# A change to a kernel

A Trainium2 kernel in raw Bass. Each change is traced through the code before it is run; then its result is given, and at the end why.

## The inputs

From the reference program:

~~~python
D_MODEL = 1024
BATCH = 1
SEQ = 512
DEPTH = 2
GRID_W = 64
CTX_LEN = 256
HEAD_DIM = 64
N_HEADS_A = 8
N_KV_A = 2
N_HEADS_B = 8
N_KV_B = 2
BRANCH_WIDTH = 512
CONV_K = 3
WINDOW = 128
Q_BLOCK = 128
N_BRANCH = 3
N_EXPERTS = 16
EXPERT_HIDDEN = 1024
CAPACITY_FACTOR = 2
ROPE_BASE = 10000.0
EPS = 1e-6
NEG_INF = -1e30
KV_A = N_KV_A * HEAD_DIM
KV_B = N_KV_B * HEAD_DIM
KV_END = 2 * KV_A + 2 * KV_B
OFF_QA = KV_END
OFF_QB = OFF_QA + N_HEADS_A * HEAD_DIM
OFF_CONV = OFF_QB + N_HEADS_B * HEAD_DIM
OFF_GATE = OFF_CONV + 3 * BRANCH_WIDTH
PROJ_WIDTH = OFF_GATE + N_BRANCH * D_MODEL
DEPTH_2 = 1
A_HEADS = D_MODEL // (2 * HEAD_DIM)
A_KV_HEADS = max(1, A_HEADS // 4)
A_WINDOW = 128
B_HEADS = D_MODEL // (2 * HEAD_DIM)
B_PATTERNS = ((128, 1), (512, 4), (2048, 16))
BLOCK = 128
ROPE_THETA = 10000.0
NEG = -1e30
A_WIDTH = A_HEADS * HEAD_DIM
A_KV_WIDTH = A_KV_HEADS * HEAD_DIM
B_WIDTH = B_HEADS * HEAD_DIM
MIX_WIDTH = A_WIDTH + B_WIDTH
IN_WIDTH = sum(IN_SPLITS)
def setup_inputs(seed=0):
    out = dict(first_inputs(seed))
    for name, value in second_inputs(seed + 1).items():
        if name != "x":
            out[name + "_2"] = value
    return out
def setup_inputs(seed=0):
    import zlib
    import numpy as np
    out = dict(_drawn_inputs(seed))
    spreads = {}
    factors = {'ctx': 3.119,
     'g_mix': 4.549,
     'g_ffn': 5.887,
     'qg_a': 8.0,
     'kg_a': 8.0,
     'qg_b': 8.0,
     'kg_b': 8.0,
     'sink_b': 8.0,
     'norm_gain_2': 2.706,
     'q_norm_a_2': 8.0,
     'k_norm_a_2': 8.0,
     'sinks_a_2': 8.0,
     'q_norm_b_2': 8.0,
     'k_norm_b_2': 8.0}
    for name, (base, spread) in spreads.items():
        noise = np.random.default_rng([zlib.crc32(name.encode()), seed]).standard_normal(out[name].shape)
        drawn = base * np.exp(spread * noise) if base else spread * noise
        out[name] = __import__('jax').numpy.asarray(drawn.astype(out[name].dtype))
    for name, factor in factors.items():
        out[name] = (out[name] * factor).astype(out[name].dtype)
    return out
~~~

## The kernel

This version passes the check below. Parts that the changes do not touch are left out, as marked.

~~~python
from contextlib import ExitStack
import numpy as np
import concourse.bass as bass
from concourse import mybir
F32 = mybir.dt.float32
ALU = mybir.AluOpType
ACT = mybir.ActivationFunctionType
AX = mybir.AxisListType
P = 128
D = 1024
KD = D // P
NX, NC = 512, 256
NT = NX + NC
DEPTH = 2
HD = 64
# ... lines 16 to 20 left out
CX, CC = 2 * NX // E, 2 * NC // E
SCALE = HD ** -0.5
NEG = -1e30
CH = 256
RING = 6
MORE = 13
KV_END, OFF_QA, OFF_QB, OFF_CONV, OFF_GATE = 512, 512, 1024, 1536, 3072
# ... lines 28 to 34 stand in the diff
PROWS = (80, 92)
M_DIL, M_BAND, M_PREV, M_NEXT = 0, 4 * P, 2 * P, 4 * P
def constants():
    c = np.zeros((P, C_END), np.float32)
    c[:, C_ID:C_ID + P] = np.eye(P)
    for w in range(2):
# ... lines 41 to 51 stand in the diff
        dist = P * b + q - k
        count = ((dist >= 0) & (dist <= 128)) * 1 + ((dist >= 0) & (dist % 4 == 0)) + ((dist >= 0) & (dist % 16 == 0))
        c[:, C_MASK2 + M_DIL + n * P:C_MASK2 + M_DIL + (n + 1) * P] = np.where(
            count > 0, np.log(np.maximum(count, 1)) / SCALE, NEG)
    c[:, C_MASK2 + M_BAND:C_MASK2 + M_BAND + P] = np.where(k > q, 0, NEG)
    c[:, C_MASK2 + M_BAND + P:C_MASK2 + M_BAND + 2 * P] = np.where(k <= q, 0, NEG)
    c[:, C_MASK + M_PREV:C_MASK + M_PREV + P] = np.where(k >= q, 0, NEG)
    c[:, C_MASK + M_NEXT:C_MASK + M_NEXT + P] = np.where(k <= q, 0, NEG)
    c[:, C_IOTA:C_IOTA + NX] = np.arange(NX)
    n4 = HD // 4
    inv = np.float32(10000.0) ** (-np.arange(n4, dtype=np.float32) / np.float32(n4))
    t = np.arange(NX)
    ang = np.concatenate([(t // 64).astype(np.float32)[:, None] * inv, (t % 64).astype(np.float32)[:, None] * inv], 1)
    n2 = HD // 2
    inv2 = np.float32(10000.0) ** (-np.arange(n2, dtype=np.float32) / np.float32(n2))
# ... lines 67 to 75 stand in the diff
        self.sem, self.at = sem, {k: n + 1 for n, k in enumerate(keys)}
        assert len(self.at) == len(keys)
def program(nc, x, c, ctx_in, c_ctx, w_ada, b_ada, g_mix, g_ffn, w_in, qg_a, kg_a, qg_b, kg_b, sink_b, conv_w,
            w_branch, w_out, w_router, w_e_gate, w_e_up, w_e_down, norm_gain_2, w_in_2, q_norm_a_2, k_norm_a_2,
            sinks_a_2, q_norm_b_2, k_norm_b_2, w_out_2, consts, out):
    with ExitStack() as stack:
        def sb(name, shape):
            return stack.enter_context(nc.sbuf_tensor(name, shape, F32))
        def sem(name):
            return stack.enter_context(nc.semaphore(name))
        ps = stack.enter_context(nc.psum_tensor("ps", [P, 8 * 512], F32))
# ... lines 87 to 89 left out
        merged = sb("merged", [P, KD * NT])
# ... lines 91 to 94 left out
        con = sb("con", [P, C_HELD])
# ... lines 96 to 107 left out
        pr = sb("prob", [P, 4, NT])
# ... lines 109 to 125 left out
        half_rows = nc.dram_tensor("expert_sums_c", (2 * NC, D // 2), F32).ap()
        sums = {"x": nc.dram_tensor("expert_sums_x", (NX, D), F32).ap(), "c": half_rows.rearrange("(t h) f -> t (h f)", h=2)}
        clear = qbuf[:, 0:D]
        in_order = [nc.dram_tensor(f"expert_input_{w}", (D,), F32).ap() for w in ("shift", "scale")]
        apart = mod[:, 0, 0:2 * KD].rearrange("p (n k) -> p n k", n=2)
        sq, rs = sqrs[:, 0:NT], sqrs[:, NT:2 * NT]
        ident = con[:, C_ID:C_ID + P]
        prob, probT = pr[:, 0:2, :], pr[:, 2:4, :]
# ... lines 134 to 140 stand in the diff
            "p (b k a) (g t) -> p b k a g t", b=2, k=2, g=2)
        mrow = [sq[:, n * CH:(n + 1) * CH] for n in (1, 2)]
        mrow2 = sq[:, CH:3 * CH].rearrange("p (w f) -> p w f", w=2)
        macc = [[vbuf[:, 0:D], vbuf[:, D:2 * D]],
                [kbuf[:, 0:D], pr[:].rearrange("p k t -> p (k t)")[:, 0:D]]]
        ADA_GROUPS = [(m, g) for m in range(DEPTH) for g in range(6) if (m, g) >= (0, 2)]
        rden_t = rs[:, 0:4 * P].rearrange("p (k t) -> p k t", k=4)
        turned = [b[:].rearrange("p (b k a g t) -> p b k a g t", b=2, k=6, a=2, g=2) for b in (merged, hT)]
        h3 = hT[:].rearrange("p (k t) -> p k t", k=KD)
        m3 = merged[:].rearrange("p (k t) -> p k t", k=KD)
        tok = merged[:].rearrange("p (t d) -> p t d", t=6)
# ... lines 152 to 159 left out
        q2b = merged[:, 8 * NX:12 * NX].rearrange("p (k t) -> p k t", k=4)
        sg2 = merged[:, 0:8 * NX].rearrange("p (k t) -> p k t", k=8)
# ... lines 162 to 169 left out
        gathered = [[vbuf[:, 0:D], vbuf[:, D:2 * D], merged[:, 0:D]], [merged[:, 0:D], merged[:, D:2 * D]]]
        token_rows = [obuf[:].rearrange("p (t d) -> p t d", t=6), tok]
        back = [obuf[:, n * D:(n + 1) * D] for n in (3, 4, 5)] + [merged[:, n * D:(n + 1) * D] for n in (1, 2, 3)]
        def four(cols):
            return cols.rearrange("p (k t) -> p k t", k=4)
# ... lines 175 to 177 left out
        weight_sums = [four(b) for b in (kbuf[:, D:D + 512], vbuf[:, 2 * D:2 * D + 512], pr[:].rearrange("p k t -> p (k t)")[:, D:D + 512],
                                         rs[:, 0:512])]
        iota = con[:, C_IOTA:C_IOTA + NX]
        flat = pr[:].rearrange("p k t -> p (k t)")
        gaps = [kbuf[:, D:D + 512], vbuf[:, 2 * D:2 * D + 512], sqrs[:, D:D + 512], qbuf[:, D:D + 512]]
        early_places = [obuf[:, 4 * D:6 * D], obuf[:, 2 * D:4 * D], vbuf[:, 0:2 * D]]
        late_places = [gaps, merged[:, 4 * D:6 * D], merged[:, 2 * D:4 * D], flat[:, 0:2 * D], [flat[:, 2 * D:3 * D], sqrs[:, 0:D]]]
# ... lines 185 to 211 left out
        wrs = pr[:, 3, 0:2 * KD * E].rearrange("p (w k e) -> p w k e", w=2, k=KD)
        bcol = pr[0:E, 3, 256:258]
        diag = pr[0:E, 3, 288:288 + 2 * E].rearrange("p (w e) -> p w e", w=2)
        brep = pr[:, 3, 320:320 + 6 * E].rearrange("p (t e) -> p t e", t=6)
        rtok = lsum[:, 0, :]
        s_cond = sem("cond_loaded")
        s_ident, s_const, s_param, s_x, s_rope2, s_router, s_out = (sem(n) for n in (
# ... lines 219 to 230 left out
        def units_first(l, br):
            units = []
            streams = [("x", i) for i in range(NX // P)] + ([("c", i) for i in range(NC // P)] if l == 0 else [])
            for st, i in streams:
# ... lines 235 to 245 left out
                for g in range(4):
                    units.append(dict(br=br, q0=q0, t=q0 // P, g=g, heads=(g, 4 + g), kj=br,
                                      segs=segs, lo=lo, hi=hi, tiles=tiles, mask=mask, vcols=(0, HD)))
            return units
        def units_second(br):
            units = []
            for i in range(NX // P):
                a = max(0, i - 1) if br == 0 else 0
                n = (i - a + 1) * P
                for g in range(4):
                    heads = (g, 4 + g) if br == 0 else (2 * g, 2 * g + 1)
                    units.append(dict(br=br, q0=i * P, t=i, g=g, heads=heads, kj=0 if br == 0 else g, segs=[(0, n, a * P)],
                                      lo=0, hi=n, tiles=list(range(a, i + 1)),
                                      mask=M_BAND + 2 * P - n if br == 0 else M_DIL + 4 * P - n,
                                      vcols=(0, HD) if br == 0 else (P + heads[0] * HD, P + heads[1] * HD)))
# ... lines 261 to 266 left out
        def side_steps(l):
# ... lines 268 to 273 left out
            for m in range(4):
                for w in ("conv_c", "conv_x"):
                    for a in range(2 - l):
                        steps += [late + [("side", l, w, m, a, 0)]] + [[("side", l, w, m, a, q)] for q in range(1, (4, 2)[a])]
# ... lines 278 to 283 stand in the diff
            order, side = [], side_steps(l)
            for s in range(n + 2 + behind):
                p = s - behind
                banks = (len(units[p]["tiles"]) + 1) // 2 if 0 <= p < n else 0
                if s < n:
                    order.append(("S", l, s))
                if p % 4 == 3 and 3 <= p < n:
                    order.append(("Q", l, p // 4))
                if banks:
                    order.append(("T", l, p, 0))
                if side:
                    order += side.pop(0)
                if s < n:
                    order.append(("E", l, s))
                    if s % 4 == 3 and (l, units[s]["br"]) in SINK:
                        order.append(("K", l, s // 4))
                if banks > 1:
                    order.append(("T", l, p, 1))
                if p % 4 == 0 and p >= 4:
                    order.append(("R", l, p // 4 - 1))
                if p >= 2:
                    h, part = (p - 2) // 2, p % 2
                    if h < n // 2:
                        order.append(("V", l, h, part))
                        if part and h % 2:
                            order.append(("O", l, h // 2))
                if banks > 2:
                    order.append(("T", l, p, 2))
# ... lines 312 to 331 stand in the diff
            if l > 0:
                return jobs
            def long(j):
                return {"hsum": 0, "wsum": 0, "gate2": 2}.get(j[0], 1)
            assert not any(j[0] in SHORT for j in jobs)
            groups = [(m, g) for m in range(DEPTH) for g in range(6) if (m, g) >= (0, 2)]
            todo = [("acc",) + group + (q,) for group in groups for q in range(4)]
            count, passed, share = len(todo), 0, sum(map(long, jobs)) - 4
            order, due = [], []
            for j in jobs:
                order.append(j)
                passed += long(j)
                while due and due[0][0] <= passed:
                    order.append(due.pop(0)[1])
                while todo and (count - len(todo)) * share < passed * count:
                    k = todo.pop(0)
                    order.append(k)
                    if k[3] == 3:
                        due += [(passed + 2, ("rsum",) + k[1:3]), (passed + 3, ("adag",) + k[1:3])]
            assert not todo
            return order + [k for _, k in due]
        def tail_first():
# ... lines 354 to 372 left out
        def tail_second():
# ... lines 374 to 379 left out
        def plan_layer(l):
            first = [("qk", l, "ka"), ("qk", l, "kb")] + [("qk", l, f"{w}{j}") for w in ("qa", "qb") for j in range(4)]
            if l == 1:
                first = first[2:4] + first[0:2] + first[4:]
            first += [("v", l, 0), ("v", l, 1)]
# ... lines 385 to 387 left out
            dense = conv + [(w, l, br, d) for br in (2, 0, 1) if br not in in_pairs for d in range(KD) for w in ("gate", "branch")]
            if pairs:
                dense[3:3] = [("wsum",) + pairs[0]]
                dense[2:2] = [("hsum", l)]
            for at, p in enumerate(pairs):
                dense += [("gate2",) + p] + [("wsum",) + q for q in pairs[at + 1:at + 2]]
                dense += [("branch", l, p[1], 2 * p[2] + m) for m in range(2)]
# ... lines 395 to 401 stand in the diff
            first += [("qk", 2, f"kb{j}") for j in range(4)] + [("qk", 2, f"qb{j}") for j in range(4)]
            first += [("v", 2, 1), ("v", 2, 2)] + [("silg", 2, d) for d in range(4)]
            return pipelined(2, first) + attention_order(2) + [("wt", 2, m, t) for m in range(4) for t in range(NX // P)]
        SEVEN = ("p1", "p6", "p5", "p7", "p2", "p4", "p3")
# ... lines 406 to 411 left out
        def of(*kinds):
            return [j for j in every if j[0] in kinds]
        def event(name, keys):
            return Count(sem(name), keys)
        sq_ready = event("square_ready", [("n", 0, "mix", d) for d in range(KD)] + of("lg") + [("n", 2, "mix", d) for d in range(KD)])
# ... lines 417 to 419 left out
        xw_ready = event("mixed_in", of("wout"))
        rw_ready, diag_ready = event("router_scaled", of("rb")), event("router_bias_diag", of("rb"))
# ... lines 422 to 431 left out
        hs_of = {n: [j for j in PLAN[n] if j[0] == "hs"] for n in range(3)}
        rms_ready = event("root_ready", [("norm", 0, "mix")] + hs_of[0] + [("ss", 0, "x"), ("ss", 0, "c"), ("norm", 1, "mix", 0), ("norm", 1, "mix", NX)]
                          + hs_of[1] + [("ss", 1, "x"), ("norm", 2, "mix")] + hs_of[2])
        hs_number = {j: n for m in range(3) for n, j in enumerate(hs_of[m])}
# ... lines 436 to 441 stand in the diff
        oc_ready = event("conv_ready", of("conv_b"))
        s_ready = event("scores_copied", [j + (a,) for j in of("S") for a in range(2)])
        p_ready = event("exp_ready", [j + (a,) for j in of("E") for a in range(2)])
        sd_ready = event("sink_shifted", of("K"))
        sx_ready = event("sink_exp_ready", of("K"))
        rc_ready = event("row_sum_inverted", of("Q"))
        bank_jobs = [of("T", "R")[r::2] for r in range(2)]
# ... lines 449 to 451 left out
        pv_done = event("values_summed", of("V"))
        oT_ready = event("outT_ready", of("O"))
        PAIR_FIRST = {l: next((j[1:] for j in PLAN[l] if j[0] == "gate2"), None) for l in range(DEPTH)}
        before_pair = {}
        for l in range(DEPTH):
            dense_jobs = [j for j in PLAN[l] if j[0] in ("gate2", "branch")]
            last = [None, None]
            for j in dense_jobs:
                if j[0] == "gate2":
                    before_pair[j[1:]] = tuple(last)
                last["gate2 branch".split().index(j[0])] = j
        token_sums_ready, weight_sums_ready = event("token_sums_ready", of("hsum")), event("weight_sums_ready", of("wsum"))
        seven_full = event("seven_products_full", [j[1:] + (p,) for j in of("gate2") for p in SEVEN])
        first_product = event("first_product_copied", [j[1:] for j in of("gate2")])
        seven_added = event("seven_products_added", [j[1:] + (q,) for j in of("gate2") for q in ("u2", "u3", "22", "21", "12")])
        pair_sigmoid = event("gate_pair_sigmoid", [j[1:] + (q,) for j in of("gate2") for q in ("c", "11", "22", "21", "12")[j[1]:]])
        sig_ready = event("gate_sigmoid", of("gate", "silg"))
        gate_used = event("gate_used", of("branch", "silg"))
        ada_copied = event("modulation_copied", [j for j in of("adf") if j[3] == 3] + of("rsum"))
        ada_done = event("modulation_ready", of("adft", "adag"))
        acc_used = event("modulation_chunk_used", of("acc"))
# ... lines 473 to 477 left out
        tok_ready = event("tok_ready", of("tok"))
# ... lines 479 to 486 left out
        xt_ready, out_added = event("x_in_token_order", of("xt")), event("out_added", of("wt"))
        ROUNDS = E // QUAD
# ... lines 489 to 493 left out
        def first_pieces(i):
# ... lines 495 to 505 left out
            else:
                for n, u in enumerate((12, 13, 14, 17)):
                    put(u, ("back", i, 2 * n), ("back", i, 2 * n + 1))
                for n, u in enumerate((18, 19)):
# ... lines 510 to 640 left out
        def cols(w, lo, n):
# ... lines 642 to 646 left out
        def paired(w, lo, jj):
            hs = [2 * jj, 4 + 2 * jj, 2 * jj + 1, 5 + 2 * jj]
# ... lines 649 to 719 left out
        def chunk_dmas(key):
# ... lines 721 to 739 left out
            if name == "branch":
                if key[2] < 2:
                    return by_heads(w_branch[l, key[2]], n * CH, CH, 8)
                return [((slice(None), 8, slice(0, 4), slice(0, CH)), cols(w_branch[l, key[2]], n * CH, CH))]
# ... lines 744 to 751 left out
        for n, jobs in enumerate((FIRST + PLAN[0], PLAN[1], PLAN[2])):
# ... lines 753 to 764 left out
        def load_params(eng, l):
# ... lines 766 to 777 left out
            for n, g in enumerate((qg_a, kg_a, qg_b, kg_b)):
                for r in range(2):
                    param(prob[PQK + n:PQK + n + 1, l, r * HD:(r + 1) * HD], g[l:l + 1, :])
            param(sinks[:, l, :], sink_b[l].partition_broadcast(P))
            if l == 1:
                rows(PEXTRA, norm_gain_2[0])
                for n, g in enumerate((q_norm_a_2, k_norm_a_2, q_norm_b_2, k_norm_b_2)):
                    for r in range(2):
                        param(prob[PEXTRA + 8 + n:PEXTRA + 9 + n, 1, r * HD:(r + 1) * HD], g)
# ... lines 787 to 792 left out
        def qk_dest(l, name):
            if l < 2:
                return {"ka": k3[:, 0, :], "kb": k3[:, 1, :]}.get(name) if name[0] == "k" else o4[:, "ab".index(name[1]), int(name[2]), :]
            return {"ka": k2a, "qa": q2a, "kb": k2b, "qb": q2b}[name[:2]][:, int(name[2:] or 0), :]
        def gain_col(l, name):
            n = ("qa", "ka", "qb", "kb").index(name[:2])
            return pv[:, l, PQK + n:PQK + n + 1] if l < 2 else pv[:, 1, PEXTRA + 8 + n:PEXTRA + 9 + n]
        def attn_bufs(l, br):
            if l < 2:
# ... lines 802 to 809 stand in the diff
                return pr_second[:, 2 * (p % 3) + a, 0:u["hi"] - u["lo"]]
            return pr[:, 2 * (p % 2) + a, 0:u["hi"] - u["lo"]]
        def stats(tile, t, u, a):
            c = 2 * u["g"] + a
# ... lines 814 to 818 left out
        def turned_to(j):
            l, p, b = j[1:]
            n = min(2, len(UNITS[l][p]["tiles"]) - 2 * b)
            to = exps_of(l, p)[:, p // 2 % 2, 2 * b:2 * b + n, :, p % 2, :]
            at = TBANK[bank_of[j]]
            return to, ps[:, at:at + n * 256].rearrange("p (k a t) -> p k a t", k=n, a=2)
# ... lines 825 to 828 left out
        o_number = {j[1:]: n for n, j in enumerate(of("O"))}
        of_pair = {}
        for j in of("T"):
            of_pair.setdefault(j[1:3], []).append(j)
        @block.tensor
        def _(pe):
# ... lines 835 to 849 left out
            def begin(key, slot=None):
                if slot is None:
                    slot, turn[0] = turn[0], (turn[0] + 1) % 3
                if slot == 2 and in_banks[0]:
                    for r in range(2):
                        pe.wait_ge(tb_done[r].sem, bank_at[r])
                    in_banks[0] = False
                n = used[slot]
                used[slot] += 1
                job[key] = [slot, n, None]
                if n:
                    pe.wait_ge(free[slot], n)
                return BANK[slot]
            def part(mm, key):
                slot = job[key][0]
                parts[slot] += 1
                mm.then_inc(full[slot], 1)
                job[key][2] = parts[slot]
# ... lines 868 to 881 left out
            def need(ev, key):
                pe.wait_ge(ev.sem, ev.at[key])
# ... lines 884 to 939 left out
            def run(j):
# ... lines 941 to 1066 left out
                elif kind == "rb":
                    pe.wait_ge(s_router, 16 * (l + 1))
                    need(ada_done, ("adag", l, SH2 // 8))
                    b = begin(j)
# ... lines 1071 to 1073 left out
                elif kind == "rr":
                    need(diag_ready, ("rb", l))
                    b = begin(j)
# ... lines 1077 to 1079 left out
                elif kind == "lg":
                    d, st = j[2:]
                    slot = HEAD_SUMS if st == "x" else SIDE
                    if d == 0:
                        begin(("lg", l, st), slot)
# ... lines 1085 to 1087 left out
                    mm = pe.matmul(ps[0:E, BANK[slot]:BANK[slot] + e - a], wrs[:, "xc".index(st), d, :], xT[:, d, a:e],
# ... lines 1089 to 1091 left out
                elif kind == "ss":
                    t0, t1 = TILES_OF[j[2]]
                    need(acc_ready, j[1:])
                    b = begin(j)
# ... lines 1096 to 1099 left out
                elif kind == "lt":
                    t0, t1 = TILES_OF[j[2]]
                    need(lgT_ready, j[1:])
                    b = begin(j)
# ... lines 1104 to 1107 left out
                elif kind == "tok":
                    t = j[2]
                    b = begin(j, 2 if j == LAST_CTX else None)
# ... lines 1111 to 1113 left out
                elif kind == "affT":
                    t0, t1 = TILES_OF[j[2]]
                    b = begin(j, 0 if j[2] == "c" else None)
# ... lines 1117 to 1123 left out
                elif kind == "chosen":
                    need(picked, j[1:])
                    b = begin(j)
                    mm = spread_ranks(b, j[2])
                    part(mm, j)
                elif kind == "hs":
                    if j == hs_of[0][0]:
                        pe.wait_ge(s_const, 16)
                    need(qsq_ready, ("qk",) + j[1:])
                    b = begin(j, HEAD_SUMS)
                    for a, e in halves(width(*j[1:])):
# ... lines 1135 to 1145 stand in the diff
                    if first_of_branch(l, j[2]):
                        need(q_ready, last_rot(l, u["br"]))
                    b = [begin(j + (a,), a) for a in range(2)]
                    for n, (c0, w, k0) in enumerate(u["segs"]):
                        for a in range(2):
                            r = slice(a * HD, (a + 1) * HD)
# ... lines 1152 to 1155 left out
                elif kind == "T":
# ... lines 1157 to 1160 left out
                    for n, m in enumerate(range(2 * j[3], min(2 * j[3] + 2, len(u["tiles"])))):
# ... lines 1162 to 1171 left out
                elif kind == "V":
# ... lines 1173 to 1179 left out
                    if not late:
                        for r in range(2):
                            last = [t for t in bank_jobs[r] if t[0] == "T" and t[1] == l and t[2] // 2 == h]
                            if last:
                                need(tb_done[r], last[-1])
# ... lines 1185 to 1191 left out
                    for g, m, a in steps[cut:] if late else steps[:cut]:
                        r = slice(a * HD, (a + 1) * HD)
# ... lines 1194 to 1197 left out
                        mm = pe.matmul(out_, v(tiles[m], col), exp_, start=m == 0, stop=m == len(tiles) - 1,
                                       tile_position=(0, a * HD))
                    mm.then_inc(pv_done.sem, 1)
            def experts_first():
                for slot in (HEAD_SUMS, SIDE):
                    pe.wait_ge(free[slot], used[slot])
                def piece(p):
                    kind, i, n = p
                    at = FIRST_PIECES.index(p)
# ... lines 1207 to 1343 left out
            def experts_second():
# ... lines 1345 to 1399 left out
                for step in PAIR_STEPS:
# ... lines 1401 to 1418 left out
                    for j in range(2):
                        for h in range(2):
                            for e in range(2):
                                s0 = pair * P + e * CX
                                to = ps[e * CX:(e + 1) * CX, b + h * 512:b + (h + 1) * 512]
                                if own[e] == IN_XT:
                                    to = to.rearrange("p (h f) -> p h f", h=2)
                                mm = pe.matmul(to, lhs[:, k - 1 + j, s0:s0 + CX], second_weights(own[e], j, h),
# ... lines 1427 to 1432 left out
            pe.wait_ge(s_ident, 16)
            pe.wait_ge(s_cond, 32)
            b = begin(("cond", 0))
            part(pe.transpose(ps[:, b:b + 2 * KD], cond, ident[0:2 * KD, 0:2 * KD]), ("cond", 0))
            pe.wait_ge(s_x, 32)
            for d in range(KD):
                b = begin(("xT", d))
# ... lines 1440 to 1454 left out
        def _(sp):
            def load(n):
                slot = chunk_at[n][0]
                if chunk_prev[n] is not None:
                    done, value = chunk_end[chunk_prev[n]]
                    sp.wait_ge(done, value)
                if RING <= n - LOOPC[0] < RING + len(FIRST_PLACES):
                    done, value = chunk_end[LOOPC[0] - 1]
                    sp.wait_ge(done, value)
                    if slot == RING:
                        sp.wait_ge(rows_written[0, "x"], 64)
                        sp.wait_ge(rows_written[0, "c"], 32)
                elif second_first.get(slot) != n:
                    pass
                elif slot == IN_XT:
                    sp.wait_ge(hpre.sem, hpre.at[1, "mix", KD - 1, NX])
                elif slot == IN_KQ or slot == GAPS:
                    sp.wait_ge(acc_ready.sem, acc_ready.at[1, "x"])
                elif slot == MIDDLE - 1:
                    sp.wait_ge(xw_ready.sem, xw_ready.at["wout", 1, KD - 1, "x"])
                elif slot == MIDDLE:
                    sp.wait_ge(rows_written[1, "x"], 64)
                elif MIDDLE < slot <= SCRATCH:
                    sp.wait_ge(chosen_ready.sem, chosen_ready.at[1, "x"])
                    sp.wait_ge(rows_landed[1, "x"], 32)
                elif slot >= RING:
                    sp.wait_ge(gate_used.sem, gate_used.at["branch", 1, 1, KD - 1])
                for at, src in chunks[n]:
# ... lines 1483 to 1488 left out
                        dst = ring3(slot, k)[rows, ks, cs]
                    sp.dma_start(dst, src).then_inc(w_full[slot], 16)
            def write_rows(l, st, a, e):
                for t in range(a, e):
# ... lines 1493 to 1504 stand in the diff
            write_rows(0, "x", 0, 2)
            load(LOOPC[0] + 3)
            write_rows(0, "x", 2, 4)
            load(LOOPC[0] + 4)
# ... lines 1509 to 1513 left out
            later = ONCE_AT.index(23)
# ... lines 1515 to 1523 left out
            for j in of("wt"):
                m, t = j[2:]
                sp.wait_ge(out_added.sem, out_added.at[j])
                sp.dma_start(out[0, t * P:(t + 1) * P, m * CH:(m + 1) * CH], xtok[t][:, m, :]).then_inc(s_out, 16)
            sp.wait_ge(s_out, 16 * len(of("wt")))
        @block.gpsimd
        def _(pool):
# ... lines 1531 to 1540 left out
            def add_rows(i):
                if i == 0:
                    pool.wait_ge(s_zeroed, 16 * NT // P)
                for pair in range(2):
                    pool.wait_ge(first_out.sem, first_out.at[i, pair])
                    for e in range(2):
                        n = QUAD * i + 2 * pair + e
                        own = slice(e * CX, (e + 1) * CX)
                        pool.indirect_dma_start(sums["x"], bass.IndirectOffsetOnAxis(slots[0:CX, 0, n:n + 1], 0),
# ... lines 1550 to 1555 left out
            def bring_back():
                for t in range(NT // P):
                    st, r = ("x", t * P) if t < NX // P else ("c", t * P - NX)
                    pool.dma_start(back[t], sums[st][r:r + P, :]).then_inc(s_back, 16)
# ... lines 1560 to 1563 left out
            pool.wait_ge(q_ready.sem, q_ready.at["rot", 0, "ka"])
            for t in range(NT // P):
                st, r = ("x", t * P) if t < NX // P else ("c", t * P - NX)
                pool.dma_start(sums[st][r:r + P, :], clear).then_inc(s_zeroed, 16)
            for l in range(DEPTH):
                if l == 1:
# ... lines 1570 to 1578 left out
                    pool.dma_start(con[:, C_COS:C_HELD], consts[:, C_COS2:C_END]).then_inc(s_rope2, 16)
                    pool.dma_start(con[:, C_MASK:C_MASK + 6 * P], consts[:, C_MASK2:C_COS2]).then_inc(s_rope2, 16)
# ... lines 1581 to 1601 left out
        class Engine:
            def __init__(self, eng, step_sem):
                self.eng, self.step, self.n, self.phases = eng, step_sem, 0, 0
            def do(self, ins, ev=None, key=None):
                if ev is None:
                    self.n += 1
                    ins.then_inc(self.step, 1)
                    self.eng.wait_ge(self.step, self.n)
                else:
                    ins.then_inc(ev.sem, 1)
                    self.eng.wait_ge(ev.sem, ev.at[key])
            def need(self, ev, key):
                self.eng.wait_ge(ev.sem, ev.at[key])
            def read(self, key):
                slot, _, value = job[key]
                self.eng.wait_ge(full[slot], value)
                return BANK[slot]
            def release(self, key):
                self.eng.sem_inc(free[job[key][0]], 1)
# ... lines 1621 to 1625 left out
        def _(act):
# ... lines 1627 to 1634 left out
            for d in range(KD):
                if d % 2:
                    A.need(xT_ready, d)
                else:
                    b = A.read(("xT", d))
                    A.do(sc.copy(xT[:, d, :], ps[:, b:b + NT]))
                    A.release(("xT", d))
                A.do(func(h3[:, d, :], xT[:, d, :], ACT.Square), sq_ready, ("n", 0, "mix", d))
            last_rs = [None]
            def root(to, key, w, n):
                b = A.read(key)
                A.do(func(to[:, 0:w], ps[:, b:b + w], ACT.Sqrt, bias=epsn[:, n == D:(n == D) + 1]), rms_ready, key)
                A.release(key)
# ... lines 1648 to 1666 left out
            def token_tile(j):
# ... lines 1668 to 1671 left out
                A.release(j)
            def run(j):
                kind, l = j[0], j[1]
                if kind == "adf" and j[3] == 3:
                    b = A.read(j[:3])
                    A.do(sc.copy(mrow[j[2]], ps[:, b:b + CH]), ada_copied, j)
                    A.release(j[:3])
                elif kind == "ns":
                    root(rs, ("norm", 0, "mix"), NT, D)
                elif kind == "nc":
# ... lines 1682 to 1684 left out
                    A.release(key)
                    norm((1, "mix"), NT, [(NX, NT)])
                elif kind == "rsum":
# ... lines 1688 to 1690 left out
                    A.release(j)
                    group_turned.append(("adag",) + j[1:])
                elif kind == "qk":
                    w = width(l, j[2])
                    n = hs_number[("hs",) + j[1:]]
                    b = A.read(j)
                    if n >= 2:
                        A.read(hs_of[l][n - 2])
                    elif l > 0:
                        A.read(("affT", l - 1, "x"))
# ... lines 1701 to 1706 stand in the diff
                        A.need(qn_ready, hs_of[l][n - 2])
                    elif n == 0:
                        A.need(*last_rs[0])
                    root(roots[n % 2], j, width(*j[1:]), HD)
                elif kind == "v":
# ... lines 1712 to 1717 left out
                    A.release(j)
                elif kind == "conv_c":
# ... lines 1720 to 1725 left out
                    A.release(j)
# ... lines 1727 to 1734 left out
                elif kind == "ss":
# ... lines 1736 to 1739 left out
                    A.release(("lg", l, st))
                    b = A.read(j)
                    sums = ps[:, b:b + 2 * (t1 - t0)].rearrange("p (t z) -> p t z", z=2)[:, :, 0]
                    A.do(func(rtok[:, t0:t1], sums, ACT.Sqrt, bias=epsn[:, 1:2]), rms_ready, j)
                    A.release(j)
# ... lines 1745 to 1750 left out
                elif kind == "gate2":
# ... lines 1752 to 1756 left out
                    if l == 0:
# ... lines 1758 to 1760 left out
                        A.release(j + ("x",))
# ... lines 1762 to 1811 left out
            def experts_first():
# ... lines 1813 to 1839 left out
                def squares(h, sides):
                    last = ROUNDS - 1
# ... lines 1842 to 1952 left out
        def _(dve):
# ... lines 1954 to 2006 left out
            def modulation_group(j):
# ... lines 2008 to 2018 left out
                for m, (sc_, gain_at) in enumerate(((SC1, PG_MIX), (SC2, PG_FFN))):
# ... lines 2020 to 2023 left out
            def modulation_first(j):
# ... lines 2025 to 2034 left out
                V.release(j)
# ... lines 2036 to 2042 left out
            def run(j):
                kind, l = j[0], j[1]
                w = width(l, j[2] if kind in ("qk", "hs") else "")
# ... lines 2046 to 2064 left out
                elif kind == "pv":
# ... lines 2066 to 2068 left out
                    V.do(v.tensor_scalar(pv[:, 1, PEXTRA + 8:PEXTRA + 12], pv[:, 1, PEXTRA + 8:PEXTRA + 12], HD ** 0.5, None, ALU.mult))
                    V.do(v.tensor_scalar(nsink[:, :, :], sinks[:, :, :], -1.0, None, ALU.mult))
                    V.do(v.tensor_scalar(amp4[:, 2, 0, :, 0], pv[:, 1, PEXTRA:PEXTRA + KD], D ** 0.5, None, ALU.mult), amp_ready, (2, 0))
                elif kind == "qk":
                    b = V.read(j)
                    if j in RAW:
                        V.do(v.tensor_tensor(qk_dest(*j[1:])[:, 0:w], ps[:, b:b + w], rsn, ALU.mult), raw_scaled, j)
                    else:
                        V.need(qsq_ready, j)
                        V.do(v.tensor_copy(qk_dest(*j[1:])[:, 0:w], ps[:, b:b + w]))
                    V.release(j)
# ... lines 2080 to 2082 left out
                elif kind == "hs":
                    V.need(rms_ready, j)
                    root = roots[hs_number[j] % 2]
                    V.do(v.reciprocal(root[:, 0:w], root[:, 0:w]))
# ... lines 2087 to 2099 stand in the diff
                    a, e = ((0, 512), (512, NT))[half]
                    u, y = conv_u, q3[:, m]
                    tap = [pv[:, l, PCONV + 4 * t + m:PCONV + 4 * t + m + 1] for t in range(3)]
# ... lines 2103 to 2107 left out
                    V.release(j)
# ... lines 2109 to 2116 left out
                elif kind == "conv_b":
# ... lines 2118 to 2120 left out
                    V.release(j)
# ... lines 2122 to 2141 left out
                elif kind == "gate2":
# ... lines 2143 to 2154 left out
                    V.release(j)
                    V.need(seven_full, j[1:] + ("p3",))
                    V.do(v.tensor_tensor(c12, c12, third, ALU.add), seven_added, j[1:] + ("12",))
                    V.release(j + ("c",))
# ... lines 2159 to 2290 left out
                elif kind == "O":
# ... lines 2292 to 2294 left out
                    sums = ps[:, b:b + 512].rearrange("p (k t) -> p k t", k=4)
# ... lines 2296 to 2368 left out
            def experts_first():
# ... lines 2370 to 2408 left out
                last = ROUNDS - 1
# ... lines 2410 to 2506 left out
~~~

## The check

Each version is built for the chip and then run in the instruction-level simulator with its race detector on. The run must end, and the outputs must be finite and agree with the reference within bounds. A version can fail by a data race, a semaphore race, a deadlock, NaN or inf, wrong values, a read of memory that it has not written, or a refusal by the build. The simulator fills memory that was never written with NaN and refuses most reads of bytes that still belong to an earlier tile. The race detector takes semaphore waits and drains, with what follows from them, as order. Queue order serves between TensorE's matmuls and transposes, except in the row-tile case below; on another engine it does not order a compute instruction's write after an earlier compute instruction's read, whatever the distance. It also counts as data races, when nothing orders them, two engines on one PSUM bank and 32-partition quadrant, reads included; two matmuls from different row tiles of one tiling mode into one bank and quadrant; and two Pool instructions in which different Q7 cores both read or both write the same 16 partitions, the cores being counted from each operand's start partition. A wait on an engine's compute instruction covers its earlier compute instructions. Most reads of SBUF or PSUM bytes last written under another tensor's name are refused, padding included.

## Change 1, to the kernel above

~~~diff
--- before.py
+++ after.py
@@ -28,7 +28,7 @@
 Q2A, K2A, G2A, Q2B, K2B, V2B, G2B, W2 = 0, 512, 768, 1280, 1792, 2304, 2816, 3328
 PB_ADA, PG_MIX, PG_FFN, PCONV, PQK, PEXTRA = 0, 48, 56, 64, 76, 80
 SH1, SC1, GT1, SH2, SC2, GT2 = (8 * j for j in range(6))
-C_ID, C_PICK, C_ROT, C_HEAD, C_MASK, C_IOTA = 0, 128, 136, 264, 392, 392 + 7 * P
+C_ID, C_PICK, C_HEAD, C_MASK, C_IOTA = 0, 128, 136, 264, 264 + 7 * P
 C_COS = C_IOTA + NX
 C_SIN, C_HELD = C_COS + NX, C_COS + 2 * NX
 C_MASK2, C_COS2, C_SIN2, C_END = C_HELD, C_HELD + 6 * P, C_HELD + 6 * P + NX, C_HELD + 6 * P + 2 * NX
@@ -41,11 +41,7 @@
         for r in range(4):
             c[32 * r + w, C_PICK + 2 * r + w] = 1.0
     for f in range(P):
-        h, r = f // HD * HD, f % HD
-        if r < HD // 2:
-            c[h + r + HD // 2, C_ROT + f] = -1.0
-        else:
-            c[h + r - HD // 2, C_ROT + f] = 1.0
+        h = f // HD * HD
         c[h:h + HD, C_HEAD + f] = 1.0
     q, k = np.arange(P)[:, None], np.arange(P)[None, :]
     for n, b in enumerate((2, 2, 1, 0)):
@@ -67,9 +63,9 @@
     ang2 = t.astype(np.float32)[:, None] * inv2
     for f in range(P):
         c[f, C_COS:C_COS + NX] = np.cos(ang[:, f % n2])
-        c[f, C_SIN:C_SIN + NX] = np.sin(ang[:, f % n2])
+        c[f, C_SIN:C_SIN + NX] = np.sin(ang[:, f % n2]) * (-1 if f % HD < n2 else 1)
         c[f, C_COS2:C_COS2 + NX] = np.cos(ang2[:, f % n2])
-        c[f, C_SIN2:C_SIN2 + NX] = np.sin(ang2[:, f % n2])
+        c[f, C_SIN2:C_SIN2 + NX] = np.sin(ang2[:, f % n2]) * (-1 if f % HD < n2 else 1)
     return c
 class Count:
     def __init__(self, sem, keys):
@@ -134,7 +130,8 @@
         cond = pr[0:2 * KD, 2, 0:P]
         roots = [rs, pr[:, 1, :]]
         squares = [sq, pr[:, 2, :]]
-        turn_term = pr[:, 0, 0:NX]
+        turn_terms = [[pr[:, n, 0:NX].rearrange("p (c f) -> p c f", c=2) for n in (0, 3)]] * 2
+        turn_terms.append([pr[:, 0, 0:NX].rearrange("p (c f) -> p c f", c=2), pr[:, 0:2, NX:NT]])
         rsn = pr[:, 3, 0:NX]
         conv_u = vbuf[:, 2 * D - NX:2 * D + NC]
         turned_band = hT[:].rearrange("p (k t) -> p k t", k=KD)[:, :, NX:NT].rearrange(
@@ -278,6 +275,8 @@
                         steps[-1].append((w, l, m, a))
                         late = [("conv_taps", l, m, a)] if w == "conv_x" else []
             return steps + [late]
+        def last_rot(l, br):
+            return ("rot", l, "qb3" if br else "qa3")
         def attention_order(l):
             units = UNITS[l]
             n, behind = len(units), TURN_BEHIND[l]
@@ -312,20 +311,23 @@
             assert not side
             return order
         def pipelined(l, jobs):
-            order, sums, rots = [], [], []
+            order, sums, rots, swaps = [], [], [], []
             for j in jobs:
                 order.append(j)
-                while len(rots) > (0 if j[0] == "v" and l < 2 else 1):
+                if swaps:
+                    order.append(("swap",) + swaps.pop(0))
+                while len(rots) > 1:
                     order.append(rots.pop(0))
                 if sums:
                     t = sums.pop(0)
                     order.append(("hs",) + t)
                     rots.append(("rot",) + t)
+                    swaps.append(t)
                 if j[0] == "qk":
                     sums.append(j[1:])
-            order += rots
+            order += [("swap",) + t for t in swaps] + rots
             for t in sums:
-                order += [("hs",) + t, ("rot",) + t]
+                order += [("hs",) + t, ("swap",) + t, ("rot",) + t]
             return order
         SHORT = ("rb", "rr", "lg")
         def with_modulation(l, jobs):
@@ -395,7 +397,10 @@
             first = pipelined(l, first)
             if l == 1:
                 first.insert(1, ("nc", l))
-            return first + attention_order(l) + with_modulation(l, dense) + (tail_first, tail_second)[l]()
+            attention, last = attention_order(l), first.pop()
+            assert last == last_rot(l, 1)
+            attention.insert(attention.index(("S", l, 1)) + 1, last)
+            return first + attention + with_modulation(l, dense) + (tail_first, tail_second)[l]()
         RAW = (("qk", 2, "ka"), ("qk", 2, "qa0"), ("qk", 2, "qa1"))
         def plan_second():
             first = list(RAW) + [("v", 2, 0)] + [("qk", 2, f"qa{j}") for j in range(2, 4)]
@@ -436,6 +441,9 @@
         qsq_ready = event("head_square_ready", of("qk"))
         qn_ready = event("head_normed", of("hs"))
         q_ready = event("head_rotated", of("rot"))
+        s_swapped = [sem(f"head_halves_swapped{n}") for n in range(2)]
+        rots = of("rot")
+        rot_number = {j[1:]: n for n, j in enumerate(rots)}
         v_ready = event("values_ready", of("v"))
         cg_ready = event("conv_gate_copied", of("conv_c"))
         cu_used = event("conv_input_used", of("conv_taps"))
@@ -802,8 +810,6 @@
                 return o4[:, br], k3, lambda t, c0: v4[:, br, t, c0:c0 + HD]
             return (q2a, q2b)[br], (k2a, k2b)[br], lambda t, c0: v2[:, t, c0:c0 + HD]
         PARAM_DMAS = (3 + 1 + 8 + 1, 3 + 1 + 8 + 1 + 1 + 8 + 1)
-        def last_rot(l, br):
-            return ("rot", l, "qb3" if br else "qa3")
         pr_second = pr[:].rearrange("p k t -> p (k t)").rearrange("p (k t) -> p k t", t=NX)
         def scored(l, p, a, u):
             if l == 2:
@@ -1135,11 +1141,8 @@
                         mm = pe.matmul(ps[:, b + a:b + e], con[:, C_HEAD:C_HEAD + P], squares[hs_number[j] % 2][:, a:e],
                                        start=True, stop=True)
                     part(mm, j)
-                elif kind == "rot":
-                    need(qn_ready, ("hs",) + j[1:])
-                    b = begin(j)
-                    part(pe.matmul(ps[:, b:b + NX], con[:, C_ROT:C_ROT + P], qk_dest(*j[1:])[:, 0:NX],
-                                   start=True, stop=True), j)
+                elif kind in ("swap", "rot"):
+                    pass
                 elif kind == "S":
                     u = UNITS[l][j[2]]
                     q, k, _ = attn_bufs(l, u["br"])
@@ -1493,12 +1496,12 @@
                     r = (t - TILES_OF[st][0]) * P
                     sp.wait_ge(tok_ready.sem, tok_ready.at["tok", l, t])
                     sp.dma_start(rows[l, st][r:r + P, :], token_rows[l][:, t, :]).then_inc(rows_written[l, st], 16)
-            sp.dma_start(con[:, 0:C_ROT], consts[:, 0:C_ROT]).then_inc(s_ident, 16)
+            sp.dma_start(con[:, 0:C_HEAD], consts[:, 0:C_HEAD]).then_inc(s_ident, 16)
             sp.dma_start(tok[:, 0:4, :], x[0].rearrange("(t p) d -> p t d", p=P)).then_inc(s_x, 16)
             sp.dma_start(tok[:, 4:6, :], ctx_in[0].rearrange("(t p) d -> p t d", p=P)).then_inc(s_x, 16)
             for n in range(RING + 4):
                 load(n)
-            sp.dma_start(con[:, C_ROT:C_HELD], consts[:, C_ROT:C_HELD]).then_inc(s_const, 16)
+            sp.dma_start(con[:, C_HEAD:C_HELD], consts[:, C_HEAD:C_HELD]).then_inc(s_const, 16)
             end = RING + 4
             for n in range(end, LOOPC[0] + 3):
                 load(n)
@@ -1701,6 +1704,15 @@
                     if j in RAW:
                         A.need(raw_scaled, j)
                     A.do(func(squares[n % 2][:, 0:w], qk_dest(*j[1:])[:, 0:w] if j in RAW else ps[:, b:b + w], ACT.Square), qsq_ready, j)
+                elif kind == "swap":
+                    n = rot_number[j[1:]]
+                    A.need(qn_ready, ("hs",) + j[1:])
+                    if n >= 2:
+                        A.need(q_ready, rots[n - 2])
+                    t = qk_dest(*j[1:])[:, 0:NX].rearrange("p (c f) -> p c f", c=2)
+                    for r in range(0, P, HD // 2):
+                        to, at = slice(r, r + HD // 2), r + HD // 2 if r % HD == 0 else r - HD // 2
+                        act.dma_start(turn_terms[l][n % 2][to], t[at:at + HD // 2]).then_inc(s_swapped[n % 2], 16)
                 elif kind == "hs":
                     n = hs_number[j]
                     if n >= 2:
@@ -2087,13 +2099,15 @@
                     t = qk_dest(*j[1:])[:, 0:w]
                     V.do(v.scalar_tensor_tensor(t, t, gain_col(*j[1:]), root[:, 0:w], ALU.mult, ALU.mult), qn_ready, j)
                 elif kind == "rot":
-                    t = qk_dest(*j[1:])[:, 0:NX]
+                    def halved(cols):
+                        return cols.rearrange("p (c f) -> p c f", c=2)
+                    t, n = halved(qk_dest(*j[1:])[:, 0:NX]), rot_number[j[1:]]
+                    turn_term = turn_terms[l][n % 2]
                     if j[1:] == (0, "ka"):
                         dve.wait_ge(s_const, 16)
-                    b = V.read(j)
-                    V.do(v.tensor_tensor(turn_term, ps[:, b:b + NX], con[:, C_SIN:C_SIN + NX], ALU.mult))
-                    V.release(j)
-                    V.do(v.tensor_tensor(t, t, con[:, C_COS:C_COS + NX], ALU.mult))
+                    dve.wait_ge(s_swapped[n % 2], 16 * (P // (HD // 2)) * (n // 2 + 1))
+                    V.do(v.tensor_tensor(turn_term, turn_term, halved(con[:, C_SIN:C_SIN + NX]), ALU.mult))
+                    V.do(v.tensor_tensor(t, t, halved(con[:, C_COS:C_COS + NX]), ALU.mult))
                     V.do(v.tensor_tensor(t, t, turn_term, ALU.add), q_ready, j)
                 elif kind == "conv_x":
                     m, half = j[2:]
~~~

### Trace

1. The hunks, in diff order.
- Constant offsets: `C_ROT` goes, so `C_HEAD` = 136, `C_MASK` = 264, `C_IOTA` = 1160.
- `constants()`: rotation matrix removed; both sine tables get sign -1 for `f % HD < n2`.
- `turn_term` becomes `turn_terms`: layers 0 and 1 use `pr[:, 0, 0:512]` and `pr[:, 3, 0:512]`; layer 2 uses `pr[:, 0, 0:512]` and `pr[:, 0:2, 512:768]`.
- `last_rot` moves earlier in the program.
- `pipelined` gains `swap` jobs and keeps one rot pending, also over `v` jobs.
- `plan_layer` pops the last rot and puts it after `("S", l, 1)`.
- New semaphores `s_swapped[0..1]`, and `rot_number`.
- PE: the rot matmul and its PSUM slot are removed.
- SP: the two constant loads split at `C_HEAD`.
- ACT: `swap` issues four DMAs of 32 partitions.
- DVE: rot reads the DMA's result from SBUF instead of PSUM.

2. Constants. `C_COS` = 1160 + 512 = 1672, `C_SIN` = 2184, `C_HELD` = 2696, `C_COS2` = 3464. The later reloads copy `C_COS:C_HELD` from `C_COS2:C_END`, 1024 columns on each side, and 768 mask columns on each side. The SP loads cover 0:136 and 136:2696 with no hole. The names follow through.

3. Does the swap with a signed sine equal the old rotation? The old matrix gave `-x[f+32]` for `f % 64 < 32` and `x[f-32]` otherwise. For r = 0, 32, 64, 96 the source `at` is 32, 0, 96, 64. The product with the signed sine gives the same value. This closes in both tables.

4. Job order in `pipelined`, layer 0, jobs numbered 0 to 9 with `v` at 10 and 11.
- Job 0: qk0.
- Job 1: qk1, hs0.
- Job 2: qk2, swap0, hs1.
- Job 3: qk3, swap1, rot0, hs2.
- Job 4: qk4, swap2, rot1, hs3.
- Job 10: v0, swap8, rot7, hs9.
- Job 11: v1, swap9, rot8.
- The tail is rot9 alone, which is `("rot", 0, "qb3")`.

The assert in `plan_layer` holds. Layer 1 permutes only the first entries, so it also ends in qb3.

5. Could ACT and DVE wait for each other here? swap2 needs rot0, which precedes it in the order. rot0 needs swap0, issued earlier on ACT. swap1 needs hs1 on DVE, also earlier. No cycle forms in this part.

6. Semaphore values. Each swap adds 4 × 16 = 64. rot0 waits for slot 0 at 64, rot1 for slot 1 at 64, rot2 for slot 0 at 128. rot9 waits for slot 1 at 64 × 5 = 320. Layer 2 holds 13 rots, so 33 in all; rot32 waits for 64 × 17 = 1088. Can increments of swap n+2 meet the wait of rot n? `A.need(q_ready, rots[n - 2])` puts swap n+2 after rot n's last instruction, which comes after that wait. Only one group of increments is open per semaphore, which also heeds the Trainium skill's warning on the DMA page about DMAs in flight sharing a semaphore. Each wait asks for the full count. Closed.

7. Source and destination of one swap. DVE writes `t` in hs and signals `qn_ready`; ACT waits for it, then issues the DMAs. DVE multiplies `t` by cosine only after the `s_swapped` wait, so the DMAs have read it. The next DMA into the same slot waits for the final add of rot n-2. The DMA is plain, from the ACT queue, float32 to float32, SBUF to SBUF; partitions come from dim 0. Both forms of destination match the (2, 256) view of the source. DVE's operands all span 128 partitions from partition 0. Legal.

8. Layer 2 buffers. The width is 512. `roots[1]` is used at `pr[:, 1, 0:512]`, `squares[1]` at `pr[:, 2]`, `rsn` at `pr[:, 3, 0:512]`. The two terms occupy the rest of rows 0 and 1, so there is no overlap. `plan_second` keeps all its rots before attention.

9. Layers 0 and 1, the popped rot. qb3 is number 9 in layer 0 and 19 in layer 1 (10 rots each). Both are odd, so its term is `pr[:, 3, 0:512]`. The new order around it is S0, side work, E0, S1, rot qb3, then E1. Who else uses `pr[:, 3]` there? `scored` returns, for l < 2, `pr[:, 2 * (p % 2) + a, 0:u["hi"] - u["lo"]]`. Unit 1 has p % 2 = 1, so its halves are `pr[:, 2]` and, for a = 1, `pr[:, 3]` from column 0. The score rectangle lies on the pending term.

10. Which instruction writes the rectangle, and when? `s_ready = event("scores_copied", [j + (a,) for j in of("S") ...])` gives two completions for every S job, and the scores leave PE's PSUM slots `j + (a,)`. The DVE and ACT bodies of S and E are left out. The keys and the name point to an evacuation of S1 into `scored` in job S1, with E's exponential after it. On DVE that places the write to `pr[:, 3]` immediately before rot qb3.

11. Is that write ordered against the swap DMAs of qb3? Those four DMAs were issued by ACT at job 11, and their completion appears only in `s_swapped[1]` reaching 320. The single wait for 320 is in rot qb3, after S1 on DVE. The previous wait on that semaphore, rot7, asks for 256. PE passes over swap and rot with `pass`, and the scores of S1 on branch 0 do not depend on qb3's term. ACT issuing later instructions is not completion of its DMAs. So the S1 write and the DMA write to `pr[:, 3]` are unordered. Even with the DMA landing first, rot qb3 would read scores in place of swapped halves; with the DMA second, the scores are destroyed.

12. Would an evacuation on ACT save it? ACT writing `pr[:, 3]` for unit 1 is also unordered with those DMAs, and with DVE's in-place sine product, unless it waits for rot qb3. The printed wait for `last_rot` is PE's, taken on the first unit of a branch. A left-out body that writes unit 1's rectangle on DVE during E1, after the rot, would avoid it.

13. Does moving the rot risk a hang? PE's `need(q_ready, last_rot(l, u["br"]))` for branch 1 comes at that branch's first unit. If branch 0 runs first, that is well after S1. The unit list's order is left out, but the layer order ka, qa before qb agrees with it. For branch 0 the rot awaited is qa3, still before attention.

14. The other use of row 3 in layers 0 and 1 is the router's `wrs`, `bcol`, `diag`, `brep`. Attention already overwrites row 3, and the router belongs to the tail. The swap follows hs on PE and DVE, which cover their earlier instructions. No further fault is visible.

15. Weighing. Constants, sign, counts and slot reuse hold up. The collision is `pr[:, 3]` between the qb3 swap and the scores of unit 1, in layer 0 first and in layer 1 again. Nothing printed orders the DMA's write with the score write. The expected first failure is a data race in layer 0's attention, with wrong values behind it. The remaining doubt is the left-out S and E bodies.

Verdict before the run: it fails with a data race (chance of passing: 17 in 100).

### Result

The version failed with a data race.

~~~text
RaceCondition: Single-core race (core 0)
WRITE(prob) without proper synchronization with prior op WRITE(prob) that updates head_halves_swapped1 to 272, but this WRITE only waited on head_halves_swapped1 >= 256. The prior op is SDMA packets on HWDGE queue of Activation (qActDynamicHW) engines 0,1,2,3,4,5,6,7,8,9,10,11,12,13,14,15 (#51 on engine 0).
Prior Instruction I-12008 : ACT DMACopy wait:S[head_rotated]>=8 out=[dt.float32@prob_set+2304:[[3072, 32], [1, 512]]] in=[dt.float32@obuf_set+201984:[[6144, 32], [1, 512]]] queue=qActDynamicHW mode=Copy oob_is_err=True cce_op=AluOpType.bypass single_packet=False ant_dge_precooked=False  update:S[head_halves_swapped1]+=16
Current Instruction I-15422 : DVE TENSOR_TENSOR_REDUCE_ADD_MIN wait:S[psum_full1]>=11 out=[dt.float32@prob_set+2304:[[3072, 128], [1, 768]], dt.float32@nms_set+3:[[16, 128], [1, 1]]] in=[dt.float32@ps_set+1024:[[4096, 128], [1, 768]], dt.float32@zero2_set:[[16, 128], [0, 768]], 300000000000000000000000000000000000000, -0.125] isa_opcode=174 verify=True op_name=TENSOR_TENSOR_REDUCE_ADD_MIN rd1_en=True subdim=0 shape=CustomDveShape.TTSS imm2=0.0 row=1 perf_max=0 stateful=False 
~~~

## Trying a fix

Steps 9 to 11 found it: `prob_set+2304` is `pr[:, 3]`, 272 the first DMA of qb3's swap, 256 rot7's wait, and DVE's 768-column write unit 1's score half. The `+ 1` in `attention.insert` puts the rot too late; it must precede S1 on DVE.

~~~diff
--- before.py
+++ after.py
@@ -400,5 +400,5 @@
             attention, last = attention_order(l), first.pop()
             assert last == last_rot(l, 1)
-            attention.insert(attention.index(("S", l, 1)) + 1, last)
+            attention.insert(attention.index(("S", l, 1)), last)
             return first + attention + with_modulation(l, dense) + (tail_first, tail_second)[l]()
         RAW = (("qk", 2, "ka"), ("qk", 2, "qa0"), ("qk", 2, "qa1"))
~~~

DVE now waits for `s_swapped[1]` at 320 and finishes rot qb3 before S1 writes `pr[:, 3]`, in both layers. S0 writes only rows 0 and 1, so the rot still follows S0. Job sequence and counts of rots stay, and the swap on ACT waits for nothing in attention, so no cycle arises. What remains is a fault later on: layer 1's router row, the table reload, or layer 2's terms, whose neighbours are partly left out. Chance of passing: 80 in 100.

The patched version passed the check.

The run bears out the cause; the patched version was not run on a chip. The 320 named before the run is layer 0's count only: in layer 1 qb3 is rot 19, and it waits for 64 × 10 = 640. The patch cures the fault: rot qb3 is done with `pr[:, 3]` before S1 reuses it. It gives up running S1 ahead of the rot on DVE, but keeps S0 and E0 ahead. "it must precede S1" holds only while the term lies in that row. Leaving the rot in `first` would also mend it, without the new overlap.

## Why change 1 failed

Between a DMA and a compute instruction the check takes only semaphore waits and drains, with what follows from them, as order, and by the Trainium skill's DMA page only the full completion count shows that a DMA's data landed. Before the change the rotated halves came through PSUM, and `pipelined` put every rot ahead of attention; in layers 0 and 1 its `while` loop emptied `rots` at the `v` jobs. A chip would be harmed (not run): if the DMA lands before the score write, the rot reads scores as swapped halves; if after, it replaces scores in columns 0 to 511.

The trace in hindsight. The forecast of the trace was right, by the real cause; steps 9 to 11 decided it. Step 14 says too much: it calls the router's tiles the other use of row 3, but the printed views `probT` (`pr[:, 2:4, :]`) and the last of `late_places` (`flat[:, 2 * D:3 * D]`, columns 2048 to 3071) also take in row 3. Neither bears on this fault. Step 10 inferred from left-out bodies that DVE writes the scores in S1. The message shows a DVE write, and its statistic column, 3 = 2 × 1 + 1, ties it to unit 1 and half 1, which settles step 12's doubt. Step 11 leaves one loss unsaid: the rot's in-place sine product also overwrites columns 0 to 511 after the score write, whichever way the DMA falls. Step 13 rested on an unseen branch order; the patched version, with the rot just before S1, runs to its end.

To carry over. When a consumer job is moved past another job and its input is now staged by DMA in a shared buffer, list every write to that buffer between the DMA's issue and the consumer's last use, using the slot parity of that very item.
